# A change to a kernel

A Trainium2 kernel in raw Bass. Each change is traced through the code before it is run; then its result is given, and at the end why.

## The inputs

From the reference program:

~~~python
D_MODEL = 1024
BATCH = 1
SEQ = 256
DEPTH = 2
D_FF = ((8 * D_MODEL // 3 + 127) // 128) * 128
FFN_HALF = 0.5
N_SUB = 3
ML_HEADS = 4
ML_QK = D_MODEL // 2
ML_V = D_MODEL
ML_DK = ML_QK // ML_HEADS
ML_DV = ML_V // ML_HEADS
ML_CHUNK = 64
ML_IN = 2 * ML_QK + 2 * ML_V + 2 * ML_HEADS
MB_EXPAND = 2
MB_DI = MB_EXPAND * D_MODEL
MB_HEADDIM = 64
MB_HEADS = MB_DI // MB_HEADDIM
MB_GROUPS = 4
MB_HPG = MB_HEADS // MB_GROUPS
MB_STATE = 128
MB_CONV = 4
MB_CHUNK = 128
MB_CONV_DIM = MB_DI + 2 * MB_GROUPS * MB_STATE
MB_IN = 2 * MB_DI + 2 * MB_GROUPS * MB_STATE + MB_HEADS
N_MLSTM_LAYERS = (DEPTH + 1) // 2
N_MAMBA_LAYERS = DEPTH // 2
EPS = 1e-6
DEPTH_2 = 1
N_HEADS = 8
HEAD_DIM = 128
ATTN_WIDTH = N_HEADS * HEAD_DIM
CONV_WIDTH = 1024
CONV_K = 3
MOBA_BLOCK = 256
MOBA_TOPK = 3
Q_CHUNK = 8
N_BUCKETS = 32
MAX_DISTANCE = 128
IN_COLS = sum(IN_WIDTHS)
IN_OFFSETS = tuple(int(o) for o in np.cumsum(IN_WIDTHS)[:-1])
_drawn_inputs = setup_inputs
def setup_inputs(seed=0):
    out = dict(first_inputs(seed))
    for name, value in second_inputs(seed + 1).items():
        if name != "x":
            out[name + "_2"] = value
    return out
def setup_inputs(seed=0):
    import zlib
    import numpy as np
    out = dict(_drawn_inputs(seed))
    spreads = {}
    factors = {'mb_conv_b': 8.0, 'mb_D': 2.84, 'norm_g_2': 4.108, 'rel_bias_2': 14.412}
    for name, (base, spread) in spreads.items():
        noise = np.random.default_rng([zlib.crc32(name.encode()), seed]).standard_normal(out[name].shape)
        drawn = base * np.exp(spread * noise) if base else spread * noise
        out[name] = __import__('jax').numpy.asarray(drawn.astype(out[name].dtype))
    for name, factor in factors.items():
        out[name] = (out[name] * factor).astype(out[name].dtype)
    return out
~~~

## The kernel

This version passes the check below. Parts that the changes do not touch are left out, as marked.

~~~python
import numpy as np
from contextlib import ExitStack
import concourse.bass as bass
from concourse import mybir
F32 = mybir.dt.float32
F32R = mybir.dt.float32r
BF16 = mybir.dt.bfloat16
ALU = mybir.AluOpType
ACT = mybir.ActivationFunctionType
AX = mybir.AxisListType.X
P = 128
D = 1024
SEQ = 256
T = SEQ // P
KT = D // P
F = 2816
FB = 256
NF = F // FB
UNIT = 2048
SLOTS = 3
EPS = 1e-6
NEG = -1e30
H_ML, DK, DV = 4, 128, 256
# ... lines 24 to 27 left out
STAGES = 7
ROW_MOD = 0
ROW_C = ROW_MOD + 7 * 24
ROW_MBW = ROW_C + 16
# ... lines 32 to 38 stand in the diff
    def on(self, ins, k=1):
# ... lines 40 to 44 left out
    def enter(self, i, per):
        self.i, self.per, self.first = i, per, self.n
    def leave(self, steps):
        assert self.n - self.first == self.per, (self.n - self.first, self.per)
        self.n, self.i = self.first + self.per * steps, None
class Uses:
    def __init__(self, n):
        self.n, self.i, self.steps = [0] * n, None, 0
# ... lines 53 to 56 left out
    def enter(self, i, steps):
        self.i, self.steps = i, steps
    def leave(self):
        self.i = None
def build(nc, x_in, units, ada_units, rows, bcast, mlw, mlb, mbw, mbv, mbd, nw_ml, nw_mb, rel, onehot,
# ... lines 62 to 64 left out
    with ctx:
# ... lines 66 to 72 left out
        xhi = sb("xhi", [P, 16, SEQ], F32R)
        xlo = sb("xlo", [P, 16, SEQ], F32R)
        hf = sb("hf", [P, KT, SEQ])
        x = sb("x", [P, T, D])
        gp = sb("gp", [P, 2, D])
# ... lines 78 to 83 left out
        ones = sb("ones", [P, SEQ])
        zero = sb("zero", [1, 512], BF16)
        negh = sb("negh", [P, 8])
        ssx = sb("ssx", [P, 8, 8])
# ... lines 88 to 90 left out
        M = sb("M", [P, WORDS])
        ps = ctx.enter_context(nc.psum_tensor("ps", [P, 8, 512], F32))
        def m(off, *shape):
            n = int(np.prod(shape))
            assert off + n <= WORDS, off + n
            ap = M[:, off:off + n]
            return ap.rearrange("p (a b) -> p a b", b=shape[1]) if len(shape) == 2 else ap
        acc = m(0, 6144)
        araw = m(6144, 2, UNIT)
        brow = m(10240, 2, D)
        sil = m(12288, T, FB)
        g = m(12800, T, FB)
# ... lines 103 to 109 stand in the diff
        sm = m(13072, 8, 8)
# ... lines 111 to 127 left out
        hfl = hf[:, :, :].rearrange("p a b -> p (a b)")
# ... lines 129 to 141 left out
        oneh_sb = m(17024, REL)
# ... lines 143 to 148 stand in the diff
        w_hi = [sem(f"w_hi{s}") for s in range(SLOTS)]
        w_lo = [sem(f"w_lo{s}") for s in range(SLOTS)]
# ... lines 151 to 157 stand in the diff
            gt_ps gt_hi gt_lo
            ml_gate ml_na ml_e ml_u ml_l ml_rows ml_em ml_ct ml_cols ml_sc ml_nm ml_arg ml_E ml_ST ml_nd
# ... lines 160 to 164 left out
        S = {k: sem(k) for k in names}
        y_done = [sem(f"y_done{t}") for t in range(T)]
        x_new = [sem(f"x_new{t}") for t in range(T)]
        s1_ok = [sem(f"s1_ok{t}") for t in range(T)]
        sil_ok = [sem(f"sil_ok{t}") for t in range(T)]
        g_ok = [sem(f"g_ok{t}") for t in range(T)]
        pj_ok = [sem(f"pj_ok{b}") for b in range(2)]
        pj_free = [sem(f"pj_free{b}") for b in range(2)]
        KIND = ["ffn", "ml", "ffn", "ffn", "mb", "ffn", "hy"][:STAGES]
        FFN_NO = {0: 0, 2: 1, 3: 2, 5: 3}
# ... lines 175 to 177 left out
        ONE = 1
        LAST, used = {}, [0] * SLOTS
        for n_, kind_ in enumerate(KIND):
# ... lines 181 to 183 left out
            else:
                if kind_ == "hy":
                    used_before_hy = list(used)
                blocks, outs = {"ml": (6, 4), "mb": (10, 8), "hy": (20, 12)}[kind_]
# ... lines 188 to 193 left out
        def wait_y(eng, n, t):
            if t == 0:
# ... lines 196 to 211 stand in the diff
            us = Uses(SLOTS)
            aunit = [0]
            ua = Uses(2)
            def load(s, index):
                n = us.next(s)
                if us.i is not None or n > 0:
# ... lines 218 to 228 stand in the diff
                    sp.wait_ge(S["gp_ok"], k)
                sp.dma_start(brow[:, :, :], bass.AP(bcast.tensor, k * 2 * D, [[0, P], [1, 2 * D]]))\
                  .then_inc(S["brow_in"], 16)
# ... lines 232 to 236 left out
            sp.dma_start(negr_sb[0:H_AT, :], negrow[:, :]).then_inc(S["bias_in"], 16)
            sp.dma_start(rel_sb[0:32, :], rel[:, :]).then_inc(S["bias_in"], 16)
            for a in range(2, 8):
# ... lines 240 to 249 stand in the diff
            sp.dma_start(mlw_sb[:, :, :], mlw).then_inc(S["mlc_in"], 16)
            sp.dma_start(mlb_sb[0:4, :], mlb[0:4, :]).then_inc(S["mlc_in"], 16)
            sp.dma_start(mlb_sb[32:36, :], mlb[4:8, :]).then_inc(S["mlc_in"], 16)
            sp.dma_start(mbw_sb[:, :, :], mbw).then_inc(S["mbc_in"], 16)
            sp.dma_start(mbv_sb[:, :], mbv).then_inc(S["mbc_in"], 16)
            sp.dma_start(mbd_sb[:, :], bass.AP(mbd.tensor, 0, [[0, P], [1, H_MB]])).then_inc(S["mbc_in"], 16)
# ... lines 256 to 289 stand in the diff
                        sp.wait_ge(S["tr_ok"], 2 * n + 2)
                        sp.dma_start(nwm, bass.AP(nw_mb.tensor, 0, [[0, P], [1, DI]])).then_inc(S["nwm_in"], 16)
                    if kind == "hy":
                        for t in range(T):
                            sp.wait_ge(x_new[t], n)
                        sp.wait_ge(S["scratch_out"], 16)
                        sp.dma_start(bmr[:, :, 0:P], bass.AP(scratch.tensor, 0, [[1, P], [REL, H_AT], [1, P]]))\
# ... lines 297 to 311 stand in the diff
                        unit[0] += 2
                    else:
                        sp.dma_start(gp[:, 1, :], bass.AP(bcast.tensor, 13 * D, [[0, P], [1, D]])).then_inc(S["fg_in"], 16)
# ... lines 315 to 329 left out
        def _(pool):
# ... lines 331 to 345 left out
            def inv_rms(src, dst, count, ready):
# ... lines 347 to 350 left out
                pool.wait_ge(ready, taken[ready.name])
            for n, kind in enumerate(KIND):
# ... lines 353 to 362 stand in the diff
                    pool.tensor_tensor(og[:, 0, :], og[:, 0, :], nwl, ALU.mult).then_inc(S["ml_gw"], 1)
# ... lines 364 to 391 left out
        def _(act):
# ... lines 393 to 396 left out
            def hi(s):
                n = us.next(s)
                act.wait_ge(w_in[s], 16 * n + 16)
                if us.i is not None or n > 0:
                    act.wait_ge(w_used[s], n + CREDIT[s])
                act.activation(whi[:, s, :], raw[:, s, :], ACT.Copy).then_inc(w_hi[s], 1)
            def project(blocks, evacs, pb):
                with act.Fori(0, blocks) as i:
                    us.enter(i, blocks)
                    hi(0)
                    act.wait_ge(pj_ok[0], i + (pb + 1))
                    evacs(0, i)
                    n1 = i + us.n[1]
                    hi(1)
                    evacs(1, i)
                    us.leave()
# ... lines 413 to 422 left out
            def out_units(outs, more):
                for u in range(2, outs):
                    hi(u % SLOTS)
                if more:
                    hi(0)
# ... lines 428 to 435 stand in the diff
                        act.wait_ge(S["x_in"], 16)
                    else:
                        act.wait_ge(x_new[t], n)
                    act.activation(hfl[:, t * D:(t + 1) * D], x[:, t, :], ACT.Square,
                                   accum_out=ssx[:, n, t:t + 1]).then_inc(S["pre_ss"], 1)
                for half in range(2):
# ... lines 442 to 447 stand in the diff
                        if not (isinstance(done, int) and done == 0):
                            act.wait_ge(g_ok[t], done)
# ... lines 450 to 466 left out
                    act.wait_ge(w_used[2], us.n[2] + CREDIT[2])
                    act.wait_ge(S["gt_ps"], NF * f + NF)
# ... lines 469 to 475 stand in the diff
                    act.activation(gt[0:4, 5, :], gt[0:4, 4, :], ACT.Ln).then_inc(S["ml_l"], 1)
# ... lines 477 to 499 left out
# ... lines 500 to 506 stand in the diff
                    for q in range(2):
                        act.wait_ge(S["ml_tr"], q + 1)
                        act.activation(xhi[:, 4 * q:4 * q + 4, :], ps[:, 4 + 2 * q:6 + 2 * q, :], ACT.Copy)\
# ... lines 510 to 516 stand in the diff
# ... lines 517 to 576 left out
                if kind == "hy":
# ... lines 578 to 631 left out
                    for t in range(T):
                        act.wait_ge(S["hy_fx"], t + 1)
# ... lines 634 to 639 stand in the diff
                                       accum_out=ssx[:, n, 4 + t:5 + t]).then_inc(S["post_ss"], 1)
        @block.tensor
        def _(pe):
            us = Uses(SLOTS)
            pe.sem_inc(w_used[2], CREDIT[2])
            def mm(out, lhsT, rhs, start=False, stop=False):
                return pe.matmul(out, lhsT, rhs, start=start, stop=stop, skip_group_check=True)
# ... lines 647 to 650 left out
            def ready(s):
                pe.wait_ge(w_lo[s], us.next(s) + (1 + CREDIT[s]))
            def by_token(s, t, last):
                for kk in range(4):
                    k = 4 * s + kk
                    w = slice(kk * 512, kk * 512 + 512)
                    r = three(ps[:, 4 + t, :], xhi[:, k, t * P:(t + 1) * P], xlo[:, k, t * P:(t + 1) * P],
                              whi[:, s, w], wlo[:, s, w], start=(k == 0), stop=(k == 7))
                return r
# ... lines 660 to 711 left out
            def down(s, k, start=False, stop=False, done0=None):
                ready(s)
                for t in range(T):
                    for kk in range(2):
                        for n in range(2):
                            w = slice(kk * D + n * 512, kk * D + n * 512 + 512)
                            r = three(ps[:, 2 * t + n, :], xhi[:, k + kk, t * P:(t + 1) * P],
                                      xlo[:, k + kk, t * P:(t + 1) * P], whi[:, s, w], wlo[:, s, w],
                                      start=start and kk == 0, stop=stop and kk == 1)
# ... lines 721 to 738 stand in the diff
            pe.wait_ge(S["rows_in"], 16)
# ... lines 740 to 742 left out
# ... lines 743 to 749 stand in the diff
                for k in range(KT):
                    for t in range(T):
                        r = pe.transpose(ps[:, k // 2, (k % 2) * SEQ + t * P:(k % 2) * SEQ + (t + 1) * P],
# ... lines 753 to 760 stand in the diff
                            pe.wait_ge(S["hy_bm"], k - 1)
# ... lines 762 to 768 stand in the diff
                    b = NF * f
                    def turn(i):
                        for t in range(T):
                            pe.wait_ge(g_ok[t], i + (b + 1))
                        pe.wait_ge(S["gt_lo"], i + (b + ONE))
                        for kk in range(2):
                            for t in range(T):
                                r = pe.transpose(ps[:, 6, kk * SEQ + t * P:kk * SEQ + (t + 1) * P],
                                                 g[:, t, kk * P:(kk + 1) * P], ident[:, :])
                        r.then_inc(S["gt_ps"], 1)
# ... lines 779 to 782 left out
                    pe.wait_ge(S["pre_lo"], 2 * n + 2)
                    by_token(1, 0, True).then_inc(s1_ok[0], 1)
# ... lines 785 to 815 stand in the diff
                    pb = PROJ_BEFORE[n]
                    project(2, False, pb)
# ... lines 818 to 858 left out
                    for k in range(KT):
# ... lines 860 to 862 left out
                        if k % 4 == 3:
                            r.then_inc(S["ml_tr"], 1)
# ... lines 865 to 874 stand in the diff
                    pb = PROJ_BEFORE[n]
                    project(6, False, pb)
# ... lines 877 to 995 left out
        def _(dve):
            c = Count(S["acc_dve"])
            us = Uses(SLOTS)
            ua = Uses(2)
# ... lines 1000 to 1006 left out
            def lo(s):
                n = us.next(s)
# ... lines 1009 to 1022 stand in the diff
                        step(r)
                r.then_inc(a_used[s], 1)
# ... lines 1025 to 1030 stand in the diff
                        body(0, i)
                    lo(1)
                    if body:
# ... lines 1034 to 1039 stand in the diff
            def out_units(outs, more):
                for u in range(2, outs):
                    lo(u % SLOTS)
                if more:
                    lo(0)
                    lo(1)
            def mod_columns(k):
                r = ROW_MOD + 24 * k
                dve.wait_ge(S["mod_cols"], k + 1)
                mark(dve.tensor_tensor(shT[:, k, :], ps[:, 7, 0:8], cols[:, r:r + 8], ALU.add))
                step(dve.tensor_tensor(modc[:, :], ps[:, 7, 8:16], cols[:, r + 8:r + 16], ALU.add))
                dve.scalar_tensor_tensor(out=g1T[:, k, :], in0=modc[:, :], scalar=1.0, in1=cols[:, r + 16:r + 24],
# ... lines 1052 to 1064 stand in the diff
            def log1p(e, u, ln, z, u_ok, ln_ok):
                dve.tensor_scalar(u, e, 1.0, None, ALU.add).then_inc(u_ok, 1)
# ... lines 1067 to 1077 left out
            dve.wait_ge(S["wd_ps"], 1)
# ... lines 1079 to 1101 stand in the diff
                    for k in range(4 * half, 4 * half + 4):
                        r = dve.tensor_scalar(hf[:, k, :], ps[:, k // 2, (k % 2) * SEQ:(k % 2 + 1) * SEQ],
                                              g1T[:, n, k:k + 1], shT[:, n, k:k + 1], ALU.mult, ALU.add)
                    r.then_inc(S["pre_hf"], 1)
                for half in range(2):
                    dve.wait_ge(S["pre_hi"], 2 * n + half + 1)
# ... lines 1108 to 1162 stand in the diff
                    dve.wait_ge(S["mlc_in"], 64)
                    step(dve.tensor_scalar(G(1), ps[32:36, 7, 0:SEQ], mlb_sb[32:36, :], None, ALU.add))
# ... lines 1165 to 1171 left out
                    step(dve.tensor_tensor(G(8), G(0), G(7), ALU.subtract))
                    step(dve.tensor_tensor_scan(G(4), G(8), G(8), 0.0, ALU.max, ALU.max))
# ... lines 1174 to 1184 stand in the diff
                        e, q = E_ml[:, h, :], ps[:, h, 0:SEQ]
# ... lines 1186 to 1193 left out
                    for h in range(H_ML):
# ... lines 1195 to 1198 left out
                        if h:
# ... lines 1200 to 1205 stand in the diff
                                                  op0=ALU.mult, op1=ALU.max))
# ... lines 1207 to 1221 left out
                    for q in range(2):
                        dve.wait_ge(S["ml_hi"], q + 1)
# ... lines 1224 to 1230 stand in the diff
                    dve.wait_ge(S["mbc_in"], 48)
# ... lines 1232 to 1333 left out
                if kind == "hy":
# ... lines 1335 to 1420 left out
                    yb = vh
# ... lines 1422 to 1427 left out
                    for t in range(T):
                        dve.wait_ge(S["hy_fr"], t + 1)
# ... lines 1430 to 1442 stand in the diff
def _pairs(w):
# ... lines 1444 to 1450 left out
    for j, (kind, _, rest) in enumerate(stages):
# ... lines 1452 to 1471 left out
        ffn = [_ffn_units(a["ffn_w1"][layer, s], a["ffn_w3"][layer, s], a["ffn_w2"][layer, s]) for s in range(2)]
# ... lines 1473 to 1484 left out
    def ada(w, n):
        return w.reshape(4, 2, P, 3 * n, D).transpose(3, 0, 2, 1, 4).reshape(-1, P, UNIT)
    ada_units = np.concatenate([ada(a["ada_w"][0], 3), ada(a["ada_w"][1], 3), ada(a["w_ada_2"][0], 1)])
# ... lines 1488 to 1495 left out
    bcast = np.stack([adab[:, 2], post], 1).reshape(1, -1)
# ... lines 1497 to 1506 left out
        x_in=a["x"].reshape(SEQ, D), units=units, ada_units=ada_units, rows=rows, bcast=bcast, mlw=mlw,
# ... lines 1508 to 1512 left out
    args = [nc.dram_tensor(k, v.shape, mybir.dt.from_np(v.dtype), kind="ExternalInput").ap() for k, v in arrays.items()]
# ... lines 1514 to 1517 left out
~~~

## The check

Each version is built for the chip and then run in the instruction-level simulator with its race detector on. The run must end, and the outputs must be finite and agree with the reference within bounds. A version can fail by a data race, a semaphore race, a deadlock, NaN or inf, wrong values, a read of memory that it has not written, or a refusal by the build. The simulator fills memory that was never written with NaN and refuses most reads of bytes that still belong to an earlier tile.

## Change 1, to the kernel above

~~~diff
--- before.py
+++ after.py
@@ -32,7 +32,8 @@
 ROW_HYW = ROW_MBW + 5 * CONV_F
 ROWS = 384
 assert ROW_HYW + 24 <= ROWS
-ADA_GROUPS = {0: (1, 2), 2: (3,), 3: (4, 5), 5: (6,)}
+ADA_PLAN = {0: (8, 2, 4), 2: (36, 0, 2), 3: (48, 4, NF - 1), 5: (72, 0, 2)}
+ADA_ML = 24
 class Count:
     def __init__(self, sem):
         self.sem, self.n, self.i, self.per = sem, 0, None, 0
@@ -103,7 +104,11 @@
         qkT = m(0, 8, SEQ)
         vv = m(2048, T, D)
         og = m(4096, T, D)
-        am = m(6144, T, D)
+        am = m(0, T, D)
+        acc2 = m(6144, 3072)
+        araw2 = [m(16000, UNIT), hf[:, :, :].rearrange("p a b -> p (a b)")]
+        brow2 = m(4096, 2, D)
+        ml_junk = m(9216, 8, DV)
         E_ml = m(9216, H_ML, 384)
         gt = m(10752, 9, SEQ)
         colm = m(13056, T, 8)
@@ -143,6 +148,8 @@
         negr_sb = m(17408, REL)
         vrow = m(14712, 3, P)
         jrev = m(8192, P)
+        def yb_of(n):
+            return m(2048, T, D) if n == 1 else m(16000, T, D)
         def xn_of(n):
             return m(6144, T, D) if n == 6 else m(16000, T, D)
         w_in = [sem(f"w_in{s}") for s in range(SLOTS)]
@@ -151,7 +158,7 @@
         w_used = [sem(f"w_used{s}") for s in range(SLOTS)]
         a_in = [sem(f"a_in{s}") for s in range(2)]
         a_used = [sem(f"a_used{s}") for s in range(2)]
-        names = """x_in rows_in bias_in mlc_in mbc_in nwm_in scratch_in scratch_out bmr_in out_in brow_in
+        names = """x_in rows_in bias_in mlc_in mbc_in nwm_in scratch_in scratch_out bmr_in out_in brow_in brow2_in zero_acc2
             const zero_acc cols_tr cols_ok c_ok wd_ps wd_ok  acc_act acc_dve acc_pool
             post_ss post_rstd pre_ss pre_rstd xn_ok tr_ok pre_hf pre_hi pre_lo
             mod_cols mod_gate mods_ok gate_read gp_ok
@@ -196,16 +203,19 @@
                 eng.wait_ge(y_done[0], n + 1)
             else:
                 eng.wait_ge(w_used[LAST[n][0]], LAST[n][1])
-        MODS_BEFORE = {n_: 1 + sum(len(v) for k, v in ADA_GROUPS.items() if k < n_) for n_ in range(7)}
-        ADA_PEEL = {1: 2, 2: 4}
-        A_TOTAL = {}
-        at = [6, 6]
-        A_TOTAL[0] = tuple(at)
-        for n_ in (0, 2, 3, 5):
-            k = len(ADA_GROUPS[n_])
-            at = [at[0] + (12 if k == 2 else 11), at[1] + (12 if k == 2 else 1)]
-            for gr in ADA_GROUPS[n_]:
-                A_TOTAL[gr] = tuple(at)
+        GATES_BEFORE = [0, 2, 3, 4, 6, 6, 7]
+        def ada_steps(n):
+            two = ADA_PLAN[n][2]
+            return [(f_, k_, p_) for f_, k_, p_ in ((0, two, 2), (two, NF - 1 - two, 1)) if k_]
+        A_TOTAL = {"start": (4, 4)}
+        at = [4, 4]
+        for n_ in (0, 1, 2, 3, 5):
+            if n_ == 1:
+                at = [at[0] + 8, at[1] + 4]
+            else:
+                _, before_, two = ADA_PLAN[n_]
+                at = [at[0] + before_ // 2 + NF - 1, at[1] + before_ // 2 + two]
+            A_TOTAL[n_] = tuple(at)
         @block.sync
         def _(sp):
             unit = [0]
@@ -218,11 +228,11 @@
                     sp.wait_ge(w_lo[s], n + CREDIT[s])
                 sp.dma_start(raw[:, s, :], units[bass.ds(index, 1), :, :].rearrange("u p n -> p (u n)"))\
                   .then_inc(w_in[s], 16)
-            def load_ada(s, index):
+            def load_ada(s, index, place=(araw[:, 0, :], araw[:, 1, :])):
                 n = ua.next(s)
                 if ua.i is not None or n > 0:
                     sp.wait_ge(a_used[s], n)
-                sp.dma_start(araw[:, s, :], ada_units[bass.ds(index, 1), :, :].rearrange("u p n -> p (u n)"))\
+                sp.dma_start(place[s], ada_units[bass.ds(index, 1), :, :].rearrange("u p n -> p (u n)"))\
                   .then_inc(a_in[s], 16)
             def load_brow(k):
                 if k:
@@ -240,10 +250,9 @@
                 load_ada(a % 2, a)
             load(0, 0)
             load(1, 1)
-            for a in range(8, 12):
+            for a in range(8, 10):
                 load_ada(a % 2, a)
-            load_brow(0)
-            unit[0], aunit[0] = 2, 12
+            unit[0], aunit[0] = 2, 10
             sp.wait_ge(S["wd_ok"], 1)
             sp.wait_ge(S["cols_ok"], 1)
             sp.dma_start(nwl, bass.AP(nw_ml.tensor, 0, [[0, P], [1, D]])).then_inc(S["mlc_in"], 16)
@@ -256,34 +265,37 @@
             sp.dma_start(scratch[:, :], wdist[0:H_AT, :]).then_inc(S["scratch_out"], 16)
             for n, kind in enumerate(KIND):
                 if kind == "ffn":
-                    na = len(ADA_GROUPS[n])
-                    if n:
+                    if KIND[n - 1] != "ffn" and n:
                         for t in range(T):
                             sp.wait_ge(x_new[t], n)
-                    load_brow(MODS_BEFORE[n])
+                    if n == 2:
+                        sp.wait_ge(S["mod_gate"], 3)
                     load(0, unit[0])
                     load(1, unit[0] + 1)
-                    for a in range(ADA_PEEL[na]):
-                        load_ada(a % 2, aunit[0] + a)
+                    load_brow(GATES_BEFORE[n])
                     unit[0] += 2
-                    aunit[0] += ADA_PEEL[na]
-                    with sp.Fori(0, NF - 1) as i:
-                        us.enter(i, NF - 1)
-                        ua.enter(i, NF - 1)
-                        load(2, i * 3 + unit[0])
-                        load_ada(0, i * na + aunit[0])
-                        load(0, i * 3 + (unit[0] + 1))
-                        load(1, i * 3 + (unit[0] + 2))
-                        if na == 2:
-                            load_ada(1, i * na + (aunit[0] + 1))
-                        us.leave()
-                        ua.leave()
-                    unit[0] += 3 * (NF - 1)
-                    aunit[0] += na * (NF - 1)
+                    if n:
+                        for a in range(ADA_PLAN[n][1]):
+                            load_ada(a % 2, aunit[0])
+                            aunit[0] += 1
+                    for _, steps, per in ada_steps(n):
+                        with sp.Fori(0, steps) as i:
+                            us.enter(i, steps)
+                            ua.enter(i, steps)
+                            load(2, i * 3 + unit[0])
+                            load_ada(0, i * per + aunit[0])
+                            load(0, i * 3 + (unit[0] + 1))
+                            load(1, i * 3 + (unit[0] + 2))
+                            if per == 2:
+                                load_ada(1, i * per + (aunit[0] + 1))
+                            us.leave()
+                            ua.leave()
+                        unit[0] += 3 * steps
+                        aunit[0] += per * steps
                     load(2, unit[0])
                     unit[0] += 1
-                    if na == 2:
-                        load_brow(MODS_BEFORE[n] + 1)
+                    if n in (0, 3):
+                        load_brow(GATES_BEFORE[n] + 1)
                 else:
                     blocks, outs = {"ml": (6, 4), "mb": (10, 8), "hy": (20, 12)}[kind]
                     if kind == "mb":
@@ -297,15 +309,35 @@
                           .then_inc(S["bmr_in"], 16)
                         sp.dma_start(bmr[:, :, P:SEQ], bass.AP(scratch.tensor, P, [[1, P], [REL, H_AT], [1, P]]))\
                           .then_inc(S["bmr_in"], 16)
-                    with sp.Fori(0, blocks) as i:
-                        us.enter(i, blocks)
-                        load(0, i * 2 + unit[0])
-                        load(1, i * 2 + (unit[0] + 1))
-                        us.leave()
-                    unit[0] += 2 * blocks
+                    if kind == "ml":
+                        sp.wait_ge(S["tr_ok"], 2 * n + 2)
+                        sp.wait_ge(S["pre_lo"], 2 * n + 2)
+                        sp.wait_ge(S["ml_gate"], 1)
+                    for steps, per in ((4, 1), (2, 2)) if kind == "ml" else ((blocks, 0),):
+                        with sp.Fori(0, steps) as i:
+                            us.enter(i, steps)
+                            ua.enter(i, steps)
+                            load(0, i * 2 + unit[0])
+                            if per:
+                                load_ada(0, i * per + aunit[0], araw2)
+                            load(1, i * 2 + (unit[0] + 1))
+                            if per == 2:
+                                load_ada(1, i * per + (aunit[0] + 1), araw2)
+                            us.leave()
+                            ua.leave()
+                        unit[0] += 2 * steps
+                        aunit[0] += per * steps
                     for u in range(2, outs):
                         load(u % SLOTS, unit[0])
                         unit[0] += 1
+                        if kind == "ml":
+                            for s in range(2):
+                                load_ada(s, aunit[0], araw2)
+                                aunit[0] += 1
+                    if kind == "ml":
+                        sp.wait_ge(S["ml_tr"], 2)
+                        sp.dma_start(brow2[:, :, :], bass.AP(bcast.tensor, 2 * 2 * D, [[0, P], [1, 2 * D]]))\
+                          .then_inc(S["brow2_in"], 16)
                     if kind != "hy":
                         load(0, unit[0])
                         load(1, unit[0] + 1)
@@ -353,10 +385,13 @@
                 for t in range(T):
                     pool.wait_ge(S["pre_ss"], 2 * n + t + 1)
                     inv_rms(ssx[:, n, t:t + 1], ssx[:, n, 2 + t:3 + t], D, S["pre_rstd"])
-                if kind == "ffn":
-                    k = MODS_BEFORE[n]
-                    pool.wait_ge(S["mod_gate"], k)
-                    pool.memset(acc, 0.0).then_inc(S["zero_acc"], 1)
+                if n in (2, 3, 5):
+                    pool.wait_ge(S["mod_gate"], GATES_BEFORE[n])
+                    pool.memset({2: acc, 3: acc[:, 3 * D:6 * D], 5: acc[:, 0:3 * D]}[n], 0.0).then_inc(S["zero_acc"], 1)
+                if n == 1:
+                    for s in range(2):
+                        pool.wait_ge(a_used[s], A_TOTAL[0][s])
+                    pool.memset(acc2, 0.0).then_inc(S["zero_acc2"], 1)
                 if kind == "ml":
                     pool.wait_ge(S["mlc_in"], 64)
                     pool.wait_ge(S["ml_og"], 1)
@@ -428,8 +463,6 @@
                     hi(1)
             act.wait_ge(S["cols_ok"], 1)
             act.activation(cT[:, :], cols[:, ROW_C:ROW_C + 16], ACT.Silu).then_inc(S["c_ok"], 1)
-            hi(0)
-            hi(1)
             for n, kind in enumerate(KIND):
                 for t in range(T):
                     if n == 0:
@@ -442,6 +475,9 @@
                     act.wait_ge(S["pre_hf"], 2 * n + half + 1)
                     act.activation(xhi[:, 4 * half:4 * half + 4, :], hf[:, 4 * half:4 * half + 4, :], ACT.Copy)\
                        .then_inc(S["pre_hi"], 1)
+                if n == 0:
+                    hi(0)
+                    hi(1)
                 if kind == "ffn":
                     f = FFN_NO[n]
                     def silu(t, done):
@@ -469,7 +505,7 @@
                     act.activation(xhi[:, 8:10, :], ps[:, 6, :], ACT.Copy).then_inc(S["gt_hi"], 1)
                     hi(2)
                 if kind == "ml":
-                    act.wait_ge(S["gp_ok"], MODS_BEFORE[n])
+                    act.wait_ge(S["gp_ok"], GATES_BEFORE[n])
                     act.wait_ge(S["ml_na"], 1)
                     act.activation(gt[0:4, 3, :], gt[0:4, 2, :], ACT.Exp).then_inc(S["ml_e"], 1)
                     act.wait_ge(S["ml_u"], 1)
@@ -500,7 +536,7 @@
                     act.wait_ge(S["ml_r"], 1)
                     for t in range(T):
                         for h in range(H_ML):
-                            act.activation(hfl[:, (4 * t + h) * DV:(4 * t + h + 1) * DV],
+                            act.activation(ml_junk[:, 4 * t + h, :],
                                            ps[:, 2 * t + h // 2, (h % 2) * DV:(h % 2 + 1) * DV], ACT.Square,
                                            scale=sm[:, 2, 4 * t + h:4 * t + h + 1],
                                            accum_out=sm[:, 3, 4 * t + h:4 * t + h + 1]).then_inc(S["ml_ss"], 1)
@@ -510,7 +546,7 @@
                            .then_inc(S["ml_hi"], 1)
                     out_units(4, True)
                 if kind == "mb":
-                    act.wait_ge(S["gp_ok"], MODS_BEFORE[n])
+                    act.wait_ge(S["gp_ok"], GATES_BEFORE[n])
                     act.wait_ge(S["mb_na"], 1)
                     act.activation(dtt[0:H_MB, 2, :], dtt[0:H_MB, 1, :], ACT.Exp).then_inc(S["mb_e"], 1)
                     act.wait_ge(S["mbc_in"], 48)
@@ -634,6 +670,8 @@
                         act.activation(hfl[:, t * D:(t + 1) * D], x[:, t, :], ACT.Square,
                                        accum_out=ssx[:, n, 4 + t:5 + t]).then_inc(S["hy_fs"], 1)
                 else:
+                    if n == 1:
+                        act.wait_ge(a_used[1], A_TOTAL[1][1])
                     for t in range(T):
                         wait_y(act, n, t)
                         act.activation(hfl[:, t * D:(t + 1) * D], ps[:, 2 * t:2 * t + 2, :], ACT.Square,
@@ -721,18 +759,23 @@
                     if t == 0 and done0 is not None:
                         r.then_inc(done0, 1)
                 r.then_inc(w_used[s], 1)
-            def modulation(k, a):
+            def mod_sums(k):
+                return acc2 if k == 2 else acc[:, 3 * D * (k % 2):3 * D * (k % 2) + 3 * D]
+            def shift_scale(k, when):
                 for s in range(2):
-                    pe.wait_ge(a_used[s], A_TOTAL[k][s])
+                    pe.wait_ge(a_used[s], A_TOTAL[when][s])
                 if k:
                     pe.wait_ge(S["mods_ok"], k)
                 for q in range(16):
-                    r = mm(ps[:, 7, q:q + 1], acc[:, a + q * P:a + (q + 1) * P], ones[:, 0:1], start=True, stop=True)
+                    r = mm(ps[:, 7, q:q + 1], mod_sums(k)[:, q * P:(q + 1) * P], ones[:, 0:1], start=True, stop=True)
                 r.then_inc(S["mod_cols"], 1)
+            def gate(k, when):
+                for s in range(2):
+                    pe.wait_ge(a_used[s], A_TOTAL[when][s])
                 if k:
                     pe.wait_ge(S["gate_read"], k)
                 for q in range(2):
-                    r = mm(ps[:, 4 + q, :], ones[:, 0:P], acc[:, a + 2 * D + q * 512:a + 2 * D + (q + 1) * 512],
+                    r = mm(ps[:, 4 + q, :], ones[:, 0:P], mod_sums(k)[:, 2 * D + q * 512:2 * D + (q + 1) * 512],
                            start=True, stop=True)
                 r.then_inc(S["mod_gate"], 1)
             pe.wait_ge(S["const"], 5)
@@ -743,7 +786,6 @@
             pe.wait_ge(S["bias_in"], 48)
             mm(ps[0:H_AT, 5, 0:REL], rel_sb[0:32, :], oneh_sb[0:32, :], start=True, stop=True).then_inc(S["wd_ps"], 1)
             pe.wait_ge(S["wd_ok"], 1)
-            modulation(0, 0)
             for n, kind in enumerate(KIND):
                 pe.wait_ge(S["xn_ok"], 2 * n + 2)
                 xn = xn_of(n)
@@ -753,8 +795,10 @@
                                          xn[:, t, k * P:(k + 1) * P], ident[:, :])
                     if k % 4 == 3:
                         r.then_inc(S["tr_ok"], 1)
+                if n == 0:
+                    shift_scale(0, "start")
                 if kind == "hy":
-                    pe.wait_ge(S["gate_read"], MODS_BEFORE[n])
+                    pe.wait_ge(S["gate_read"], GATES_BEFORE[n])
                     pe.wait_ge(S["hy_gs"], 1)
                     for k in range(4):
                         if k >= 2:
@@ -762,7 +806,8 @@
                         mm(ps[:, 4 + k % 2, :], jrev, bmr[:, 2 * k:2 * k + 2, :], start=True, stop=True)\
                             .then_inc(S["hy_flip"], 1)
                     pe.wait_ge(S["hy_bm"], 4)
-                pe.wait_ge(S["gate_read"], MODS_BEFORE[n])
+                if n:
+                    pe.wait_ge(S["gate_read"], GATES_BEFORE[n])
                 pe.wait_ge(S["pre_lo"], 2 * n + 1)
                 if kind == "ffn":
                     f = FFN_NO[n]
@@ -785,31 +830,40 @@
                     by_token(1, 1, True).then_inc(w_used[1], 1)
                     for q in range(4):
                         mm(ps[:, q, :], zero[0:1, 0:P], zero[0:1, :], start=True)
-                    with pe.Fori(0, NF - 1) as i:
-                        us.enter(i, NF - 1)
-                        ready(0)
-                        for t in range(T):
-                            pe.wait_ge(g_ok[t], i + (b + 1))
-                            r = by_token(0, t, False)
-                        r.then_inc(w_used[0], 1)
-                        turn(i)
-                        ready(1)
-                        by_token(1, 0, True).then_inc(s1_ok[0], 1)
-                        by_token(1, 1, True).then_inc(w_used[1], 1)
-                        pe.wait_ge(S["gt_lo"], i + (b + 1 + ONE))
-                        down(2, 8)
-                        us.leave()
+                    for first, steps, _ in ada_steps(n):
+                        with pe.Fori(0, steps) as i:
+                            us.enter(i, steps)
+                            ready(0)
+                            for t in range(T):
+                                pe.wait_ge(g_ok[t], i + (b + first + 1))
+                                r = by_token(0, t, False)
+                            r.then_inc(w_used[0], 1)
+                            turn(i + first)
+                            ready(1)
+                            by_token(1, 0, True).then_inc(s1_ok[0], 1)
+                            by_token(1, 1, True).then_inc(w_used[1], 1)
+                            pe.wait_ge(S["gt_lo"], i + (b + first + 1 + ONE))
+                            down(2, 8)
+                            us.leave()
                     turn(NF - 1)
-                    for q, k in enumerate(ADA_GROUPS[n][:1]):
-                        modulation(k, 0)
+                    if n == 0:
+                        gate(0, 0)
+                        shift_scale(1, 0)
+                    else:
+                        k = {2: 3, 3: 4, 5: 6}[n]
+                        shift_scale(k, n)
+                        gate(k, n)
                     pe.wait_ge(S["gt_lo"], b + NF + ONE)
                     down(2, 8, stop=True, done0=y_done[0])
-                    for k in ADA_GROUPS[n][1:]:
-                        modulation(k, 3 * D)
+                    if n == 0:
+                        gate(1, 0)
+                    if n == 3:
+                        shift_scale(5, n)
+                        gate(5, n)
                 if kind == "ml":
                     pe.wait_ge(S["mlc_in"], 64)
                     pe.wait_ge(S["pre_lo"], 2 * n + 2)
-                    pe.wait_ge(S["mods_ok"], MODS_BEFORE[n])
+                    pe.wait_ge(S["mods_ok"], GATES_BEFORE[n])
                     for k in range(KT):
                         r = mm(ps[0:36, 7, 0:SEQ], mlw_sb[:, k, :], hf[:, k, :], start=(k == 0), stop=(k == 7))
                     r.then_inc(S["ml_gate"], 1)
@@ -865,10 +919,12 @@
                     for u in range(4):
                         pe.wait_ge(S["ml_lo"], u // 2 + 1)
                         down(u % SLOTS, 2 * u, start=(u == 0), stop=(u == 3), done0=y_done[0] if u == 3 else None)
+                    shift_scale(2, 1)
+                    gate(2, 1)
                 if kind == "mb":
                     pe.wait_ge(S["mbc_in"], 48)
                     pe.wait_ge(S["pre_lo"], 2 * n + 2)
-                    pe.wait_ge(S["mods_ok"], MODS_BEFORE[n])
+                    pe.wait_ge(S["mods_ok"], GATES_BEFORE[n])
                     for k in range(KT):
                         r = mm(ps[0:H_MB, 7, 0:SEQ], mbw_sb[:, k, :], hf[:, k, :], start=(k == 0), stop=(k == 7))
                     r.then_inc(S["mb_gate"], 1)
@@ -1009,14 +1065,14 @@
                 dve.wait_ge(w_hi[s], n + 1)
                 dve.tensor_tensor(wlo[:, s, :], raw[:, s, :], whi[:, s, :].bitcast(F32), ALU.subtract)\
                    .then_inc(w_lo[s], 1)
-            def ada(s, a, k0, after):
+            def ada(s, a, k0, after, total=acc, place=(araw[:, 0, :], araw[:, 1, :])):
                 n = ua.next(s)
                 dve.wait_ge(a_in[s], 16 * n + 16)
                 if after is not None:
                     dve.wait_ge(a_used[after[0]], after[1])
-                sums = acc[:, bass.ds((a // 4) * D, D)]
+                sums = total[:, bass.ds((a // 4) * D, D)]
                 for kk in range(2):
-                    r = dve.scalar_tensor_tensor(out=sums, in0=araw[:, s, kk * D:(kk + 1) * D],
+                    r = dve.scalar_tensor_tensor(out=sums, in0=place[s][:, kk * D:(kk + 1) * D],
                                                  scalar=cT[:, bass.ds((a % 4) * 2 + (k0 + kk), 1)], in1=sums,
                                                  op0=ALU.mult, op1=ALU.add)
                     if kk == 0:
@@ -1025,6 +1081,7 @@
             def project(blocks, body=None, per=0):
                 with dve.Fori(0, blocks) as i:
                     us.enter(i, blocks)
+                    ua.enter(i, blocks)
                     c.enter(i, per)
                     lo(0)
                     if body:
@@ -1034,6 +1091,7 @@
                         body(1, i)
                     c.leave(blocks)
                     us.leave()
+                    ua.leave()
             def after_piece(p):
                 if p % 4 in (1, 3):
                     lo((0, 1)[p % 4 == 3])
@@ -1052,13 +1110,17 @@
                                          op0=ALU.add, op1=ALU.mult).then_inc(S["mods_ok"], 1)
             def mod_gate(k):
                 dve.wait_ge(S["mod_gate"], k + 1)
-                dve.wait_ge(S["brow_in"], 16 * k + 16)
-                dve.tensor_tensor(gp[:, k % 2, :], ps[:, 4:6, :].rearrange("p a b -> p (a b)"), brow[:, 0, :], ALU.add)\
+                bw = brow2 if k == 2 else brow
+                if k == 2:
+                    dve.wait_ge(S["brow2_in"], 16)
+                else:
+                    dve.wait_ge(S["brow_in"], 16 * (k + 1 - (k > 2)))
+                dve.tensor_tensor(gp[:, k % 2, :], ps[:, 4:6, :].rearrange("p a b -> p (a b)"), bw[:, 0, :], ALU.add)\
                    .then_inc(S["gate_read"], 1)
                 dve.wait_ge(S["gate_read"], k + 1)
                 if k < 6:
                     dve.scalar_tensor_tensor(out=gp[:, k % 2, :], in0=gp[:, k % 2, :],
-                                             scalar=1.0 if k in (1, 4) else 0.5, in1=brow[:, 1, :],
+                                             scalar=1.0 if k in (1, 4) else 0.5, in1=bw[:, 1, :],
                                              op0=ALU.mult, op1=ALU.mult).then_inc(S["gp_ok"], 1)
                 else:
                     dve.tensor_copy(gp[:, k % 2, 0:1], gp[:, k % 2, 0:1]).then_inc(S["gp_ok"], 1)
@@ -1079,23 +1141,29 @@
             dve.tensor_tensor(wdist[0:H_AT, :], ps[0:H_AT, 5, 0:REL], negr_sb[0:H_AT, :], ALU.add).then_inc(S["wd_ok"], 1)
             dve.wait_ge(S["c_ok"], 1)
             dve.wait_ge(S["zero_acc"], 1)
-            last = None
-            for a in range(12):
-                ada(a % 2, a, 0, last)
-                last = (a % 2, ua.n[a % 2])
-                if a == 7:
-                    lo(0)
-                    lo(1)
-            mod_columns(0)
-            mod_gate(0)
-            for n, kind in enumerate(KIND):
-                xn = xn_of(n)
+            last = [None]
+            def ada_one(s, *args, **kw):
+                ada(s, *args[:2], last[0], *args[2:], **kw)
+                last[0] = (s, ua.n[s])
+            def normed_x(n):
                 if n == 0:
                     dve.wait_ge(S["x_in"], 16)
                 for t in range(T):
                     dve.wait_ge(S["pre_rstd"], 2 * n + t + 1)
-                    dve.tensor_scalar(xn[:, t, :], x[:, t, :], ssx[:, n, 2 + t:3 + t], None, ALU.mult)\
+                    dve.tensor_scalar(xn_of(n)[:, t, :], x[:, t, :], ssx[:, n, 2 + t:3 + t], None, ALU.mult)\
                        .then_inc(S["xn_ok"], 1)
+            ada_one(0, 0, 0)
+            normed_x(0)
+            for a in range(1, 8):
+                ada_one(a % 2, a, 0)
+            mod_columns(0)
+            for n, kind in enumerate(KIND):
+                if n == 3:
+                    ada_one(0, 0, 0)
+                if n:
+                    normed_x(n)
+                if n == 3:
+                    ada_one(1, 1, 0)
                 dve.wait_ge(S["mods_ok"], n + 1)
                 for half in range(2):
                     dve.wait_ge(S["tr_ok"], 2 * n + half + 1)
@@ -1108,55 +1176,67 @@
                     s_ = slice(4 * half, 4 * half + 4)
                     dve.tensor_tensor(xlo[:, s_, :], hf[:, s_, :], xhi[:, s_, :].bitcast(F32), ALU.subtract)\
                        .then_inc(S["pre_lo"], 1)
-                if n in (1, 4):
-                    mod_columns(n + 1)
-                    mod_gate(n + 1)
+                if n == 0:
+                    lo(0)
+                    lo(1)
+                if n == 1:
+                    mod_gate(1)
+                if n == 4:
+                    mod_columns(5)
+                    mod_gate(5)
                 if kind == "ffn":
                     f = FFN_NO[n]
                     b = NF * f
-                    na = len(ADA_GROUPS[n])
-                    k0 = 8 if ADA_GROUPS[n] == (6,) else 0
+                    k0 = 8 if n == 5 else 0
+                    a_next = {0: 8, 2: 12, 3: 2, 5: 0}[n]
                     def gate_up(t, i):
                         dve.wait_ge(sil_ok[t], i + 1)
                         if t == 0 and not (isinstance(i, int) and i == 0):
                             dve.wait_ge(S["gt_ps"], i)
                         dve.tensor_tensor(g[:, t, :], sil[:, t, :], ps[:, 4 + t, FB:2 * FB], ALU.mult)\
                            .then_inc(g_ok[t], 1)
+                    if ADA_PLAN[n][1]:
+                        for a in range(2):
+                            ada_one(a, a_next, k0)
+                            a_next += 1
                     lo(0)
                     gate_up(0, b)
                     lo(1)
                     gate_up(1, b)
-                    dve.wait_ge(S["zero_acc"], f + 2)
-                    last = None
-                    for a in range(ADA_PEEL[na]):
-                        ada(a % 2, a, k0, last)
-                        last = (a % 2, ua.n[a % 2])
-                    dve.wait_ge(a_used[last[0]], last[1])
-                    with dve.Fori(0, NF - 1) as i:
-                        us.enter(i, NF - 1)
-                        ua.enter(i, NF - 1)
-                        c.enter(i, na)
-                        lo(2)
-                        before = (1, i + ua.n[1]) if na == 2 else (0, i + ua.n[0])
-                        ada(0, i * na + ADA_PEEL[na], k0, before)
-                        dve.wait_ge(S["gt_hi"], i + (b + 1))
-                        dve.tensor_tensor(xlo[:, 8:10, :], ps[:, 6, :].rearrange("p (a b) -> p a b", b=SEQ),
-                                          xhi[:, 8:10, :].bitcast(F32), ALU.subtract).then_inc(S["gt_lo"], 1)
-                        lo(0)
-                        gate_up(0, i + (b + 1))
-                        gate_up(1, i + (b + 1))
-                        lo(1)
-                        if na == 2:
-                            ada(1, i * na + (ADA_PEEL[na] + 1), k0, (0, i + (ua.n[0] - (NF - 1) + 1)))
-                        c.leave(NF - 1)
-                        ua.leave()
-                        us.leave()
+                    if n:
+                        dve.wait_ge(S["zero_acc"], FFN_NO[n] + 1)
+                    for first, steps, per in ada_steps(n):
+                        dve.wait_ge(a_used[last[0][0]], last[0][1])
+                        with dve.Fori(0, steps) as i:
+                            us.enter(i, steps)
+                            ua.enter(i, steps)
+                            c.enter(i, per)
+                            lo(2)
+                            ada(0, i * per + a_next, k0, (per - 1, i + ua.n[per - 1]))
+                            dve.wait_ge(S["gt_hi"], i + (b + first + 1))
+                            dve.tensor_tensor(xlo[:, 8:10, :], ps[:, 6, :].rearrange("p (a b) -> p a b", b=SEQ),
+                                              xhi[:, 8:10, :].bitcast(F32), ALU.subtract).then_inc(S["gt_lo"], 1)
+                            lo(0)
+                            gate_up(0, i + (b + first + 1))
+                            gate_up(1, i + (b + first + 1))
+                            lo(1)
+                            if per == 2:
+                                ada(1, i * per + (a_next + 1), k0, (0, i + (ua.n[0] - steps + 1)))
+                            c.leave(steps)
+                            ua.leave()
+                            us.leave()
+                        a_next += per * steps
+                        last[0] = (per - 1, ua.n[per - 1])
                     dve.wait_ge(S["gt_hi"], b + NF)
                     dve.tensor_tensor(xlo[:, 8:10, :], ps[:, 6, :].rearrange("p (a b) -> p a b", b=SEQ),
                                       xhi[:, 8:10, :].bitcast(F32), ALU.subtract).then_inc(S["gt_lo"], 1)
                     lo(2)
-                    mod_columns(ADA_GROUPS[n][0])
-                    mod_gate(ADA_GROUPS[n][0])
+                    if n == 0:
+                        mod_gate(0)
+                        mod_columns(1)
+                    else:
+                        mod_columns({2: 3, 3: 4, 5: 6}[n])
+                        mod_gate({2: 3, 3: 4, 5: 6}[n])
                 if kind == "ml":
                     G = lambda j: gt[0:4, j, :]
                     dve.wait_ge(S["ml_gate"], 1)
@@ -1174,11 +1254,19 @@
                     dve.tensor_tensor(G(2), G(4), G(7), ALU.add).then_inc(S["ml_rows"], 1)
                     dve.wait_ge(S["ml_em"], 1)
                     dve.tensor_scalar(G(2), G(4), -1.0, None, ALU.mult).then_inc(S["ml_rows"], 1)
-                    project(2)
+                    def ada_ml(b, i):
+                        if b == 0:
+                            ada(0, i + ml_a[0], 0, (0, i + ua.n[0]), acc2, araw2)
+                    ml_a = [0]
+                    dve.wait_ge(S["zero_acc2"], 1)
+                    dve.wait_ge(a_used[last[0][0]], last[0][1])
+                    project(2, ada_ml, 1)
+                    ml_a[0] = 2
                     dve.wait_ge(S["ml_ct"], 1)
                     dve.tensor_copy(colm[:, :, :], ps[:, 7, 256:272].rearrange("p (a b) -> p a b", b=8))\
                        .then_inc(S["ml_cols"], 1)
-                    project(2)
+                    project(2, ada_ml, 1)
+                    last[0] = (0, ua.n[0])
                     dve.wait_ge(S["ml_cols"], 1)
                     def exponent(h):
                         dve.wait_ge(S["ml_nm"], h + 1)
@@ -1200,6 +1288,7 @@
                             after_piece(2 * h - 1)
                         dve.wait_ge(S["ml_nd"], h + 1)
                         dve.tensor_copy(sm[:, 0, h:8:4], ps[:, 6 + h % 2, 384:386]).then_inc(S["ml_den"], 1)
+                        ada_one(h % 2, 4 + h, 0, total=acc2, place=araw2)
                     after_piece(7)
                     dve.wait_ge(S["ml_den"], H_ML)
                     step(dve.scalar_tensor_tensor(out=sm[:, 1, :], in0=sm[:, 0, :], scalar=-1.0, in1=sm[:, 0, :],
@@ -1224,7 +1313,9 @@
                         dve.tensor_tensor(xlo[:, 4 * q:4 * q + 4, :], ps[:, 4 + 2 * q:6 + 2 * q, :].rearrange(
                             "p a (c b) -> p (a c) b", b=SEQ), xhi[:, 4 * q:4 * q + 4, :].bitcast(F32), ALU.subtract)\
                            .then_inc(S["ml_lo"], 1)
-                    out_units(4, True)
+                    for u in (2, 3, 4, 5):
+                        lo((2, 0, 0, 1)[u - 2])
+                        ada_one(u % 2, 6 + u, 0, total=acc2, place=araw2)
                 if kind == "mb":
                     R = lambda j: dtt[0:H_MB, j, :]
                     dve.wait_ge(S["mb_gate"], 1)
@@ -1430,13 +1521,16 @@
                         dve.scalar_tensor_tensor(out=yb[:, t, :], in0=x[:, t, :], scalar=ssx[:, n, 6 + t:7 + t],
                                                  in1=gp[:, 1, :], op0=ALU.mult, op1=ALU.mult).then_inc(S["hy_out"], 1)
                 else:
-                    yb = m(16000, T, D)
+                    yb = yb_of(n)
                     for t in range(T):
                         dve.wait_ge(S["post_rstd"], 2 * n + t + 1)
                         step(dve.scalar_tensor_tensor(out=yb[:, t, :], in0=ps[:, 2 * t:2 * t + 2, :]
                                                       .rearrange("p a b -> p (a b)"), scalar=ssx[:, n, 6 + t:7 + t],
                                                       in1=gp[:, n % 2, :], op0=ALU.mult, op1=ALU.mult))
                         dve.tensor_tensor(x[:, t, :], x[:, t, :], yb[:, t, :], ALU.add).then_inc(x_new[t], 1)
+                    if n == 1:
+                        mod_columns(2)
+                        mod_gate(2)
 def _halves(w):
     k, n = w.shape
     return w.reshape(2, 4, P, n // 512, 512).transpose(3, 0, 2, 1, 4).reshape(-1, P, UNIT)
~~~

### Trace

1. Hunks in order.
 - `ADA_PLAN` and `ADA_ML` replace `ADA_GROUPS`.
 - Buffers: `am` moves to words 0..2048. New are `acc2` 6144..9216, `araw2` (16000..18048 and `hf`), `brow2` 4096..6144, `ml_junk` 9216..11264 and `yb_of`.
 - Semaphores: `brow2_in` and `zero_acc2` are added.
 - Tables: `GATES_BEFORE`, `ada_steps` and `A_TOTAL` are recomputed.
 - SP: `load_ada` gains `place`; fewer units load at the start; the FFN loop is split; the ml stage loads 12 ada units and `brow2`.
 - Pool: in the stage loop the accumulator is cleared only at n=2, 3 and 5; `acc2` is cleared at n=1.
 - ACT: `hi(0)`, `hi(1)` move; the junk buffer changes; one `a_used[1]` wait is added.
 - PE: `modulation` splits into `shift_scale` (bank 7) and `gate` (banks 4, 5).
 - DVE: `ada` takes `total` and `place`; `mod_gate` takes `brow2` for k=2; ada work moves into the ml stage; `mod_columns(2)` and `mod_gate(2)` end n=1.

2. Counts of ada units. Start: 8 units, (4,4). n=0: `(8, 2, 4)` gives 2 peeled, 4 trips of two and 6 trips of one, 16 in all, so 24 in total and A_TOTAL (4+1+10, 4+1+4) = (15,9). ml: SP issues 4 on slot 0, then 2 on each slot, then 2 on each, so (+8,+4) = (23,13). DVE takes slot 0 four times through the two `project(2, ada_ml, 1)` calls, then `ada_one(h % 2, 4 + h, ...)` as 0,1,0,1, then `ada_one(u % 2, 6 + u, ...)` as 0,1,0,1. Slots and indices agree. n=2: 2·2+8 = 12. n=3: 4+20 = 24. n=5: 12. The sum is 84 = 7·12.

3. Does every modulation exist before its stage? Stage n waits `mods_ok` n+1. Columns 0 are made at the start, 1 at the end of n=0, 2 at the end of n=1, 3 in n=2, 4 in n=3, 5 in n=4, 6 in n=5. Gates complete as 0 (n=0), 1 (early n=1), 2 (end n=1), 3 (n=2), 4 (n=3), 5 (n=4), 6 (n=5), which fits `GATES_BEFORE` [0,2,3,4,6,6,7].

4. Can PE and DVE block each other at the end of n=0? PE runs `turn(NF - 1)`, `gate(0, 0)`, `shift_scale(1, 0)`, then waits `gt_lo`. DVE issues that `gt_lo` before `mod_gate(0)`, so neither waits on a later item of the other. `gate(1, 0)` needs `gate_read` 1, which `mod_gate(0)` gives. `load_brow(1)` waits `gp_ok` 1, from the same place. No cycle appears here.

5. Brow counts: `16 * (k + 1 - (k > 2))` asks 16, 32, then 48 for k=3. The loads are k=0, 1, then 3 at n=2, so the third load gives 48. `brow2_in` reaches 16 once. These match.

6. Reuse of `hf` as slot 1 in ml. SP waits `tr_ok`, `pre_lo` 2n+2 and `ml_gate` 1, so the PE gate product over `hf` has finished. The later ACT write of `hfl` waits `a_used[1]` 13. The old junk writes into `hfl` moved to `ml_junk`. Slot 0 at 16000 held `xn`, and `tr_ok` closes it.

7. `ml_junk` lies over `E_ml` and gt rows 0 and 1. It is written after `act.wait_ge(S["ml_r"], 1)`, and DVE has by then waited `ml_nd` for every head. Some readers of the gt rows are in lines left out. `am` over `qkT` falls at the same late point. `brow2` over `og` is loaded after `sp.wait_ge(S["ml_tr"], 2)`, and PE's transposes of `am` come after DVE's use of `og`.

8. `acc2` lies over `araw`. Pool waits `a_used` (15,9) before clearing it, so all FFN 0 reads of `araw` are over. PE reads `acc2` after (23,13). The reload of `araw` at n=2 follows `sp.wait_ge(S["mod_gate"], 3)`, so PE has finished with `acc2`. PE's banks 4, 5 and 7 at `shift_scale(2, 1)` follow its own wait on `ml_lo` 2, after DVE's evacuation of banks 4..7.

9. What else does the n=2 clear overwrite? Pool runs
 `pool.wait_ge(S["mod_gate"], GATES_BEFORE[n])` with value 3, then a memset of all of `acc`, words 0..6144. `brow2 = m(4096, 2, D)` occupies words 4096..6144, inside that range. Its reader is DVE, at the end of n=1: `bw = brow2 if k == 2 else brow`, read by the `tensor_tensor` that increments `gate_read`, and again by the `scalar_tensor_tensor` that increments `gp_ok`. Is the memset after those reads?

10. Follow Pool's waits. `mod_gate` 3 is PE's increment on the matmul of `gate(2, 1)`; DVE waits for that same value before it starts reading `brow2`. It therefore releases Pool and DVE together. Pool's other waits at n=2 are `pre_ss` 5 and 6 and its own reciprocal chain in `inv_rms`. ACT gives `pre_ss` after `act.wait_ge(x_new[t], n)`, with `x_new` at 2. DVE increments `x_new[1]` in the loop before `mod_columns(2)` and `mod_gate(2)`. So that chain covers the `yb` reads at 2048..4096, yet stops short of `brow2`. No `gate_read` or `gp_ok` wait is printed on Pool between these points; `inv_rms` only has its lines 347 to 350 hidden, and its visible wait is on `ready`.

11. Can another path order them? `xn_ok` for n=2 follows `mod_gate(2)` on DVE, but Pool does not wait on it before the memset. SP's `load_brow(3)` waits `gp_ok` 3, but SP does not signal Pool after that and before the memset. The Trainium skill's overview says engines are independent processors and that unsynchronised access to the same memory is a real hazard. After `x_new[1]`, ACT squares 1024 words and Pool computes a small chain while DVE does `mod_columns(2)` and two 1024-word operations, so the spans may overlap. A zeroed second half would make gp[0] zero; the missing order stands whatever the timing.

12. Remaining clears. At n=3 only `acc[:, 3 * D:6 * D]` is cleared, after `mod_gate` 4, and group 4 begins in 0..3D, which the n=2 clear left at zero since group 3 uses a=12 onward. At n=5 the wait is `mod_gate` 6. Their brow buffer at 10240 lies outside `acc`.

13. Forecast: the unordered pair is Pool's memset of words 4096..6144 against DVE's reads of `brow2` in `mod_gate(2)`. Nothing printed orders them on any schedule, and nothing earlier was found to fail, so a data race should be reported; wrong values would come only where the memset actually wins.

Verdict before the run: it fails with a data race (chance of passing: 7 in 100).

### Result

The version failed with a data race.

~~~text
RaceCondition: Single-core race (core 0)
READ(M) without proper synchronization with prior op WRITE(M) which is Pool instruction #38, but this READ is only synchronized with Pool instructions through #33.
Prior Instruction I-808 :  PL Memset wait:S[mod_gate]>=3 out=[dt.float32@M_set:[[18432, 128], [1, 6144]]] mode=Const constant=0  update:S[zero_acc]++1
Current Instruction I-6515 : DVE TensorTensor wait:S[brow2_in]>=16 out=[dt.float32@gp_set:[[2048, 128], [1, 1024]]] in=[dt.float32@ps_set+2048:[[4096, 128], [1, 1024]], dt.float32@M_set+4096:[[18432, 128], [1, 1024]]] op=AluOpType.add  update:S[gate_read]++1
  Fi
~~~

## Trying a fix

Steps 9 to 11 found it: prior I-808 is Pool's n=2 memset of words 0..6144 behind `mod_gate` 3. Current I-6515 is the `gate_read` `tensor_tensor` of `mod_gate(2)`, reading `brow2` at word 4096. Pool needs `gp_ok` 3, which follows both `brow2` reads.

~~~diff
--- before.py
+++ after.py
@@ -388,4 +388,5 @@
                 if n in (2, 3, 5):
                     pool.wait_ge(S["mod_gate"], GATES_BEFORE[n])
+                    pool.wait_ge(S["gp_ok"], GATES_BEFORE[n])
                     pool.memset({2: acc, 3: acc[:, 3 * D:6 * D], 5: acc[:, 0:3 * D]}[n], 0.0).then_inc(S["zero_acc"], 1)
                 if n == 1:
~~~

At n=2, `gp_ok` 3 orders the memset after both `brow2` reads. The waits of 4 at n=3 and 6 at n=5 ask for gates DVE finishes in stages 2 and 4, so no cycle appears: Pool has already given `pre_rstd`, and DVE needs `zero_acc` only later. No buffer grows. The main risk is a second fault in stages 2 to 6 or in left-out lines that the first stop hid. Chance of passing: 82 in 100.

The patched version passed the check.

The run confirms that `gp_ok` closes the race and that no second fault shows in the simulator; the patched version was not run on a chip. It cures the fault. The wait gives up only the overlap of the n=2 clear with the tail of `mod_gate(2)`. At n=3 and n=5 it adds no order, since `x_new` and `pre_ss` already lead Pool past `gp_ok` 4 and 6.

## Why change 1 failed

The deciding rule is the Trainium skill's architecture overview: engines are independent, and unsynchronised access to the same memory is a real hazard. Before the change gate 2 read `brow` at word 10240, outside `acc`, so a wait for PE's last read of the sums was enough. A chip could be harmed, reading zeros for `bw`; not run.

The trace in hindsight. Steps 9 and 10 decided it, and both hold: the cleared range contains the new buffer, and one increment releases Pool and DVE together. Recounted: (15,9), (23,13), 84 units, 48 for `brow_in` and 13 for `a_used[1]` all hold. Step 7 rested partly on left-out lines, for the gt rows and for DVE's use of `og`. The trace did not mention the order of the `brow2` DMA write and the memset; the `gp_ok` wait covers it too, through DVE's wait on `brow2_in`. The patched version keeps the other new placements from steps 6, 7 and 8, so the check accepts them; that settles nothing about a chip.

To carry over. When a change puts a new buffer inside a range that another engine later clears, check that the clear is ordered after the buffer's fill and its last read, directly or through other waits. A wait for the event that lets the reader start does not give that order.
